# A change to a kernel

A Trainium2 kernel in Tile. Each change is traced through the code before it is run; then its result is given, and at the end why.

## The inputs

From the reference program:

~~~python
D_MODEL = 1024
BATCH = 1
SEQ = 512
DEPTH = 2
N_A = DEPTH // 2
N_B = DEPTH - N_A
POOL_WINDOWS = (2, 4, 8, 16)
N_POOL_GROUPS = len(POOL_WINDOWS)
GROUP_CH = D_MODEL // N_POOL_GROUPS
HEAD_DIM = 64
N_Q_HEADS = D_MODEL // HEAD_DIM
N_KV_HEADS = 4
Q_PER_KV = N_Q_HEADS // N_KV_HEADS
WINDOW = 128
BLOCK = 128
ROPE_THETA = 10000.0
ATTN_SCALE = 1.0 / math.sqrt(HEAD_DIM)
NEG_INF = -1e30
D_FF = 2816
CONV_WIDTH = 3
RMS_EPS = 1e-6
kernel_name = "yoco_pool_swa_sink_hybrid"
_drawn_inputs = setup_inputs
def setup_inputs(seed: int = 0) -> dict:
    key = jax.random.key(seed)
    ks = jax.random.split(key, 20)
    f32 = jnp.float32
    D, F = D_MODEL, D_FF
    HQD, HKVD = N_Q_HEADS * HEAD_DIM, N_KV_HEADS * HEAD_DIM
    def gain(k, shape):
        return 1.0 + 0.05 * jax.random.normal(k, shape, f32)
    x = jax.random.normal(ks[0], (BATCH, SEQ, D), f32)
    positions = jnp.broadcast_to(jnp.arange(SEQ, dtype=jnp.int32)[None, :], (BATCH, SEQ))
    return {
        "x": x,
        "positions": positions,
        "mix_pre_g": gain(ks[1], (DEPTH, D)),
        "mix_post_g": gain(ks[2], (DEPTH, D)),
        "pool_w": jax.random.normal(ks[3], (N_A, N_POOL_GROUPS, GROUP_CH, GROUP_CH), f32) * GROUP_CH ** -0.5,
        "pool_scale": 1.0 + 0.1 * jax.random.normal(ks[4], (N_A, D), f32),
        "kv_norm_g": gain(ks[5], (D,)),
        "w_kv": jax.random.normal(ks[6], (D, 2 * HKVD), f32) * D ** -0.5,
        "w_q": jax.random.normal(ks[7], (N_B, D, HQD), f32) * D ** -0.5,
        "w_o": jax.random.normal(ks[8], (N_B, HQD, D), f32) * HQD ** -0.5,
        "sinks": jax.random.normal(ks[9], (N_B, N_Q_HEADS), f32),
        "ffn_pre_g": gain(ks[10], (DEPTH, D)),
        "ffn_post_g": gain(ks[11], (DEPTH, D)),
        "ffn_w_in": jax.random.normal(ks[12], (DEPTH, D, 2 * F), f32) * D ** -0.5,
        "ffn_conv_w": jax.random.normal(ks[13], (DEPTH, CONV_WIDTH, 2 * F), f32) * CONV_WIDTH ** -0.5,
        "ffn_conv_b": 0.01 * jax.random.normal(ks[14], (DEPTH, 2 * F), f32),
        "ffn_w_out": jax.random.normal(ks[15], (DEPTH, F, D), f32) * F ** -0.5,
    }
def setup_inputs(seed=0):
    import zlib
    import numpy as np
    out = dict(_drawn_inputs(seed))
    spreads = {}
    factors = {'sinks': 2.681, 'ffn_conv_b': 3.54}
    for name, (base, spread) in spreads.items():
        noise = np.random.default_rng([zlib.crc32(name.encode()), seed]).standard_normal(out[name].shape)
        drawn = base * np.exp(spread * noise) if base else spread * noise
        out[name] = __import__('jax').numpy.asarray(drawn.astype(out[name].dtype))
    for name, factor in factors.items():
        out[name] = (out[name] * factor).astype(out[name].dtype)
    return out
~~~

## The kernel

This version passes the check below. Parts that the changes do not touch are left out, as marked.

~~~python
import math
from contextlib import ExitStack
import numpy as np
import concourse.bass as bass
import concourse.tile as tile
from concourse import mybir
F32 = mybir.dt.float32
F32R = mybir.dt.float32r
I32 = mybir.dt.int32
AF = mybir.ActivationFunctionType
ALU = mybir.AluOpType
PSUM = bass.MemoryType.PSUM
P = 128
S = 512
D = 1024
NB = S // P
KC = D // P
FF = 2816
NF = FF // P
NH = 16
NKV = 4
HD = 64
WINDOWS = (2, 4, 8, 16)
EPS = 1e-6
SCALE = 1.0 / math.sqrt(HD)
NEG = -1e30
THETA = 10000.0
NP = NF // 2
U_POOL = 0
U_IN = (1, 55)
U_D1 = (23, 77)
U_D2 = (34, 88)
U_K, U_V, U_Q, U_O = 45, 46, 47, 51
N_UNITS = 99
N_SLOTS = 3
W_OUT = (23, 66)
W_SHIFT = -11
C_ID = 0
C_GAIN = 128
C_LATE = C_GAIN + 24
C_MASK = C_LATE
C_FREQ = C_MASK + 256
C_CONV = C_FREQ + 32
C_END = C_CONV + 2 * 44 * 4
EDGE = max(WINDOWS)
TWO_PI = 2.0 * math.pi
MAGIC = 12582912.0
def _pieces(v, bits, n):
    out = []
    for _ in range(n - 1):
        q = 2.0 ** (math.floor(math.log2(v)) + 1 - bits)
        c = math.floor(v / q) * q
        out.append(c)
        v -= c
    out.append(float(np.float32(v)))
    return out
def build(nc, tc, ctx, a, out):
    ctx_mix = ExitStack()
    pw = ctx.enter_context(tc.tile_pool(name="pw", bufs=N_SLOTS))
    pc = ctx.enter_context(tc.tile_pool(name="pc", bufs=1))
    ps = ctx.enter_context(tc.tile_pool(name="ps", bufs=8, space=PSUM))
    pd = ctx.enter_context(tc.tile_pool(name="pd", bufs=1, space=bass.MemoryType.DRAM))
    def bank(name):
        return ps.tile([P, 512], F32, tag="ps", name=name)
    warm = pc.tile([P, P], F32, tag="t4", name="warm", bufs=3)
    nc.vector.memset(warm, 1.0)
    row = pc.tile([P, D], F32, tag="bc", name="row", bufs=2)
    nc.vector.memset(row, 0.0)
    nc.sync.dma_start(row[0:1], a["pool_scale"])
    x = [pc.tile([P, D], F32, tag="x", name=f"x{b}", bufs=4) for b in range(NB)]
    def new_xT(name):
        h = pc.tile([P, NB, KC, P], F32R, tag="xTh", name=f"xTh_{name}")
        l = pc.tile([P, NB, KC, P], F32R, tag="xTl", name=f"xTl_{name}")
        return h, l
    xT = new_xT("f0")
    for h in range(2):
        nc.sync.dma_start(x[0][:, h * 512 : (h + 1) * 512], a["x"][0][:, h * 512 : (h + 1) * 512])
    cst = pc.tile([P, C_FREQ], F32, tag="cst", name="cst")
    nc.sync.dma_start(cst[:, :C_LATE], a["cst"][:, :C_LATE])
    ident = cst[:, C_ID : C_ID + P]
    mask = cst[:, C_MASK : C_MASK + 256]
    def gain_col(which, kc):
        o = C_GAIN + which * KC + kc
        return cst[:, o : o + 1]
    convs = {}
    def load_conv(l):
        convs[l] = pc.tile([P, 44 * 4], F32, tag="conv", name=f"conv{l}")
        o = C_CONV + l * 44 * 4
        nc.sync.dma_start(convs[l], a["cst"][:, o : o + 44 * 4])
    def conv_col(l, ch, k):
        o = ch * 4 + k
        return convs[l][:, o : o + 1]
    mhalf = pc.tile([P, 1], F32, tag="mhalf", name="mhalf")
    nc.gpsimd.memset(mhalf, -0.5)
    raws, slots, homes = {}, {}, {}
    sums = [[pd.tile([P, 2048], F32, tag=f"tw{l}_{p}", name=f"tw{l}_{p}") for p in range(NP)] for l in range(2)]
    def source(i):
        for l in range(2):
            if U_D1[l] <= i < U_D1[l] + NP:
                p = i - U_D1[l]
                return [(slice(0, 512), a["ws"][W_OUT[l] + p][:, 0:512]), (slice(512, 2048), sums[l][p][:, 0:1536])]
            if U_D2[l] <= i < U_D2[l] + NP:
                p = i - U_D2[l]
                return [(slice(0, 1024), a["ws"][W_OUT[l] + p][:, 1024:2048]), (slice(1024, 1536), sums[l][p][:, 1536:2048])]
        return [(slice(0, 2048), a["ws"][i if i < U_D1[0] else i + W_SHIFT])]
    def load(i):
        if i in raws or i >= N_UNITS:
            return
        r = pw.tile([P, 2048], F32, tag="raw", name=f"raw{i}", bufs=2)
        for cols, src in source(i):
            nc.sync.dma_start(r[:, cols], src)
        raws[i] = r
    def new_slot(i):
        pool, t = homes.get(i, (pw, ""))
        return tuple(pool.tile([P, 2048], F32R, tag=n + t, name=f"{n}{i}") for n in ("wh", "wl"))
    def scale(i, q):
        load(i)
        o = C_GAIN + (1 if i >= U_Q else 2) * KC + 2 * q
        r3 = raws[i][:, q * 512 : (q + 1) * 512].rearrange("p (k c) -> p k c", k=2)
        nc.gpsimd.tensor_tensor(r3, r3, cst[:, o : o + 2].unsqueeze(2).to_broadcast([P, 2, 256]), ALU.mult)
    deferred = []
    def piece(i, q, low=None, defer=False):
        if q == 0:
            load(i)
            slots[i] = new_slot(i)
        s = slice(q * 512, (q + 1) * 512)
        r, hi, lo = raws[i][:, s], slots[i][0][:, s], slots[i][1][:, s]
        nc.scalar.copy(hi, r)
        def rest():
            (low or nc.vector).tensor_tensor(lo, r, hi.bitcast(F32), ALU.subtract)
            if q == 3:
                for k in (1, 2):
                    load(i + k)
        if defer:
            deferred.append(rest)
        else:
            rest()
    def split(i):
        if i in slots or i >= N_UNITS:
            return
        load(i)
        r = raws[i]
        if U_K <= i < U_O:
            for q in range(4):
                scale(i, q)
            for q in range(4):
                piece(i, q)
            return
        hi, lo = new_slot(i)
        w = 768 if any(u <= i < u + NP for u in U_D2) else 1024
        for h in range(2):
            s = slice(h * w, (h + 1) * w)
            nc.scalar.copy(hi[:, s], r[:, s])
            nc.vector.tensor_tensor(lo[:, s], r[:, s], hi[:, s].bitcast(F32), ALU.subtract)
        slots[i] = (hi, lo)
        for k in (1, 2):
            load(i + k)
    def ahead(i, n=N_SLOTS):
        for k in range(i, i + n):
            split(k)
    def bcast_row(ap, name):
        t = pc.tile([P, D], F32, tag="bc", name=name, bufs=2)
        nc.sync.dma_start(t, ap.partition_broadcast(P))
        return t
    def rstd_of(src, junk, name):
        ss = pc.tile([P, 4], F32, tag="ss", name=f"ss_{name}", bufs=6)
        for h in range(2):
            nc.scalar.activation(junk[:, h * 512 : (h + 1) * 512], src[h], AF.Square, scale=1.0 / math.sqrt(D),
                                 accum_out=ss[:, h : h + 1])
        return rstd_end(ss)
    def rstd_end(ss):
        nc.gpsimd.tensor_scalar(ss[:, 0:1], ss[:, 0:1], EPS, None, ALU.add)
        nc.gpsimd.tensor_tensor(ss[:, 2:3], ss[:, 0:1], ss[:, 1:2], ALU.add)
        nc.gpsimd.tensor_tensor(ss[:, 3:4], ss[:, 2:3], mhalf, ALU.pow)
        return ss[:, 3:4]
    def halves(t):
        return [t[:, h * 512 : (h + 1) * 512] for h in range(2)]
    def post_norm(b, acc, grow, name):
        t = pc.tile([P, D], F32, tag="t4", name=f"pt_{name}{b}", bufs=3)
        r = rstd_of(acc, t, f"p_{name}{b}")
        gs, ts_, xs = halves(grow), halves(t), halves(x[b])
        for h in range(2):
            nc.vector.tensor_tensor(ts_[h], acc[h], gs[h], ALU.mult)
        for h in range(2):
            nc.vector.scalar_tensor_tensor(xs[h], ts_[h], r, xs[h], ALU.mult, ALU.add)
    xna, xnr = {}, {}
    def pre_a(b):
        xna[b] = pc.tile([P, D], F32, tag="t4", name=f"xn_a{b}", bufs=3)
        xnr[b] = rstd_of(halves(x[b]), xna[b], f"n_a{b}")
    def pre_b(b):
        for h in range(2):
            nc.scalar.activation(halves(xna[b])[h], halves(x[b])[h], AF.Identity, scale=xnr[b])
    def pre_norm(b, grow, name):
        xn = pc.tile([P, D], F32, tag="t4", name=f"xn_{name}{b}", bufs=3)
        r = rstd_of(halves(x[b]), xn, f"n_{name}{b}")
        for h in range(2):
            o, i = halves(xn)[h], halves(x[b])[h]
            nc.vector.scalar_tensor_tensor(o, i, r, halves(grow)[h], ALU.mult, ALU.mult)
        return xn
    def transpose_in(b, xn, xT, name):
        for h in range(2):
            pt = bank(f"tr_{name}{b}{h}")
            for k in range(4):
                kc = h * 4 + k
                nc.tensor.transpose(pt[:, k * P : (k + 1) * P], xn[:, kc * P : (kc + 1) * P], ident)
            hi = xT[0][:, b, h * 4 : (h + 1) * 4, :].rearrange("p k t -> p (k t)")
            lo = xT[1][:, b, h * 4 : (h + 1) * 4, :].rearrange("p k t -> p (k t)")
            nc.scalar.copy(hi, pt)
            nc.vector.tensor_tensor(lo, pt, hi.bitcast(F32), ALU.subtract)
    def mm3(acc, ah, al, bh, bl, first, last):
        nc.tensor.matmul(acc, ah, bh, start=first, stop=False)
        nc.tensor.matmul(acc, ah, bl, start=False, stop=False)
        nc.tensor.matmul(acc, al, bh, start=False, stop=last)
    pm = ctx_mix.enter_context(tc.tile_pool(name="mix", bufs=1, reuse_waits="tile"))
    band = pm.tile([P, 4, 2 * P + EDGE], F32, tag="band", name="band")
# ... lines 216 to 221 left out
    post_row = bcast_row(a["mix_post_g"][0], "mpost0")
# ... lines 223 to 229 left out
    def keep_busy(n):
        for _ in range(n):
            nc.tensor.matmul(scratch[:, :P], warm, warm, start=True, stop=True)
    keep_busy(13)
    wp = pm.tile([P, 8, 256], F32, tag="wp", name="wp")
    xns, xnf = {}, {}
    def mix_norm(b):
        xm = pm.tile([P, D], F32, tag="xm", name=f"xm{b}", bufs=NB)
        r = rstd_of(halves(x[b]), xm, f"m{b}")
        for h in range(2):
            nc.vector.tensor_scalar(halves(xm)[h], halves(x[b])[h], r, None, ALU.mult)
        xns[b] = xm
    parts = [pm.tile([P, D], F32R, tag=f"row{i}", name=f"row{i}") for i in range(2)]
    one = pm.tile([P, P], F32R, tag="one", name="one")
    def mix_row():
        nc.vector.tensor_copy(one, warm)
        nc.scalar.copy(parts[0], row)
        nc.vector.tensor_tensor(parts[1], row, parts[0].bitcast(F32), ALU.subtract)
    def mix_weights():
        for h in range(2):
            for i in range(2):
                nc.tensor.matmul(scale_row[h], one, parts[i][:, h * 512 : (h + 1) * 512], start=i == 0, stop=i == 1)
        pr = raws[U_POOL]
        for c in range(8):
            g = c // 2
            nc.vector.scalar_tensor_tensor(wp[:, c, :], pr[:, c * 256 : (c + 1) * 256], gain_col(0, c),
                                           scale_row[g // 2][:, (g % 2) * 256 : (g % 2 + 1) * 256], ALU.mult, ALU.mult)
    def mix_pool(b):
        d = pm.tile([P, D], F32, tag="d", name=f"d{b}", bufs=2)
# ... lines 259 to 272 left out
    def mix_map(b, d):
        acc = [bank(f"my{b}{h}") for h in range(2)]
        for g in range(4):
            o = acc[g // 2][:, (g % 2) * 256 : (g % 2) * 256 + 256]
            for k in range(2):
                c = g * 2 + k
                nc.tensor.matmul(o, d[:, c * P : (c + 1) * P], wp[:, c, :], start=k == 0, stop=k == 1)
        return acc
    def mix_post(b, acc):
        post_norm(b, acc, post_row, "m0")
    def mix_pre(b):
        xnf[b] = pre_norm(b, pre_row, "f0")
    def mix_T(b):
        transpose_in(b, xnf[b], xT, "f0")
    def low(i, q):
        piece(i, q, nc.gpsimd)
# ... lines 289 to 321 left out
    def start0():
        yield 0, (0, 2)
        mix_T(2)
        yield 1, (0, 2), (0,)
        mix_T(3)
        ctx_mix.close()
        yield 1, (0, 2), (1,)
        ahead(U_IN[0])
        rope_tables()
        yield 0, (2, 4)
        yield 1, (2, 4)
    sin_t = pc.tile([P, NB, 32], F32, tag="sin", name="sin_t")
    cos_t = pc.tile([P, NB, 32], F32, tag="cos", name="cos_t")
    def rope_tables():
        small = pc.tile([P, 32 + 2 * NB], F32, tag="t4", name="freq", bufs=3)
# ... lines 337 to 339 left out
        rp = pc.tile([P, 4, NB, 32], F32, tag="t4", name="rope_tmp", bufs=3)
# ... lines 341 to 350 left out
        src = ang
# ... lines 352 to 358 left out
        nc.scalar.activation(sin_t, r, AF.Sin)
        nc.vector.scalar_tensor_tensor(ang, r, -1.0, r, ALU.mult, ALU.max)
        nc.vector.tensor_scalar(ang, ang, -1.0, math.pi / 2, ALU.mult, ALU.add)
        nc.scalar.activation(cos_t, ang, AF.Sin)
    def up(l, xT, j, accs, blks, sides=(0, 1)):
        hi, lo = slots[U_IN[l] + j]
        hi4 = hi.rearrange("p (k s c) -> p k s c", k=KC, s=2)
        lo4 = lo.rearrange("p (k s c) -> p k s c", k=KC, s=2)
        if j not in accs:
            accs[j] = [bank(f"u{l}_{j}_{s}") for s in range(2)]
        b0, b1 = blks
        for s in sides:
            o = accs[j][s][:, b0 * P : b1 * P].rearrange("p (b t) -> p b t", t=P)
            for k in range(KC):
                mm3(o, hi4[:, k, s, :], lo4[:, k, s, :],
                    xT[0][:, b0:b1, k, :], xT[1][:, b0:b1, k, :], k == 0, k == KC - 1)
    def ffn_start(l, xT, parts):
        accs = {}
        for j, *part in parts:
            up(l, xT, j, accs, *part)
        return accs
    def ffn(l, xT, accs, post_row):
        with tc.tile_pool(name=f"ffn{l}", bufs=1, reuse_waits="tile") as pf:
            G2 = pf.tile([P, NP, 3, 256], F32, tag="G2", name=f"G2_{l}")
            with tc.tile_pool(name=f"ffn{l}a", bufs=1, reuse_waits="tile") as p1:
                first(l, xT, accs, p1, G2)
                X, Z = pass1(l, p1, G2)
            with tc.tile_pool(name=f"ffn{l}b", bufs=1, reuse_waits="tile") as p2:
                pass2(l, p2, G2, X, Z, post_row)
    g_parts, G1s = {}, {}
    def first(l, xT, accs, p1, G2):
        G1 = G1s[l] = p1.tile([P, NP * 768 + 256], F32, tag="G1", name=f"G1_{l}")
        def w4(name, dt=F32):
            return p1.tile([P, 1024], dt, tag="w4", name=name, bufs=5)
        def conv(t, u, ch):
            nc.scalar.activation(t, u, AF.Identity, bias=conv_col(l, ch, 3), scale=conv_col(l, ch, 2))
            nc.vector.scalar_tensor_tensor(t[:, 1:], u[:, : S - 1], conv_col(l, ch, 1), t[:, 1:], ALU.mult, ALU.add)
            nc.vector.scalar_tensor_tensor(t[:, 2:], u[:, : S - 2], conv_col(l, ch, 0), t[:, 2:], ALU.mult, ALU.add)
        def act(j):
            p, odd = divmod(j, 2)
            t = w4(f"t_{l}_{j}")
            tg, tv = halves(t)
            conv(tg, accs[j][0], j)
            nc.scalar.activation(tg, tg, AF.Gelu_apprx_tanh)
            conv(tv, accs[j][1], NF + j)
            o = p * 768 + 512
            if odd:
                g, tg, tv = G2[:, p, 0:3:2, :], *(v.rearrange("p (h t) -> p h t", h=2) for v in (tg, tv))
            else:
                g = G1[:, o : o + 512]
            nc.vector.tensor_tensor(g, tg, tv, ALU.mult)
        def g_sums(p):
            o = p * 768
            s2, a11, s1 = (G1[:, o + k * 256 : o + (k + 1) * 256] for k in (1, 2, 3))
            nc.gpsimd.tensor_tensor(s1, s1, G2[:, p, 2, :], ALU.add)
            nc.gpsimd.tensor_tensor(s2, s1, a11, ALU.subtract)
            nc.gpsimd.tensor_tensor(G2[:, p, 1, :], G2[:, p, 0, :], s2, ALU.subtract)
        def w_sums(p):
            q = [w4(f"q{l}_{p}_{i}") for i in range(2)]
            for i in range(2):
                nc.sync.dma_start(q[i], a["ws"][W_OUT[l] + p][:, i * 1024 : (i + 1) * 1024])
            (b11, b12), (b21, b22) = halves(q[0]), halves(q[1])
            nc.gpsimd.tensor_tensor(b22, b22, b12, ALU.subtract)
            nc.gpsimd.tensor_tensor(b12, b12, b11, ALU.subtract)
            nc.gpsimd.tensor_tensor(b11, b11, b22, ALU.add)
            nc.gpsimd.tensor_tensor(b21, b21, b11, ALU.subtract)
            nc.sync.dma_start(sums[l][p][:, 0:1024], q[0])
            nc.sync.dma_start(sums[l][p][:, 1024:1536], b22)
            nc.sync.dma_start(sums[l][p][:, 1536:2048], b21)
        def split1(p):
            o = p * 768
            nc.vector.tensor_tensor(G1[:, o : o + 256], G2[:, p, 2, :], G1[:, o + 256 : o + 512], ALU.subtract)
            h, lo = w4(f"gh_{l}_{p}", F32R), w4(f"gl_{l}_{p}", F32R)
            nc.scalar.copy(h, G1[:, o : o + 1024])
            nc.vector.tensor_tensor(lo, G1[:, o : o + 1024], h.bitcast(F32), ALU.subtract)
            g_parts[l, 1, p] = (h, lo)
        g_parts[l, 1] = split1
        for j in range(NF):
            if j >= len(accs):
                up(l, xT, j, accs, (0, NB))
            if j % 2 == 0:
                w_sums(j // 2)
            if j == NF - 1:
                split1(0)
            act(j)
            if j % 2:
                g_sums(j // 2)
            ahead(U_IN[l] + j)
    def product(l, n, p, gq, wq, accs, is_, start, stop):
        hi, lo = slots[(U_D1, U_D2)[n - 1][l] + p]
        gh, gl = g_parts[l, n, p]
        ws = slice(wq * 512, (wq + 1) * 512)
        for i in is_:
            gs = slice(gq * 256 + i * P, gq * 256 + (i + 1) * P)
            mm3(accs[i], gh[:, gs], gl[:, gs], hi[:, ws], lo[:, ws], start, stop)
    def pass1(l, p1, G2):
        split1 = g_parts[l, 1]
        X = {q: [bank(f"dn{l}_{q}_{i}") for i in range(2)] for q in (1, 6, 5, 7)}
        of = {1: (2, 0), 6: (1, 1), 5: (3, 2), 7: (0, 3)}
        NT = 2
        for p in range(NP - NT):
            split1(p + 1)
            for q in of:
                product(l, 1, p, *of[q], X[q], (0, 1), p == 0, False)
            ahead(U_D1[l] + p)
        split1(NP - 1)
        for q in of:
            for p in range(NP - NT, NP):
                product(l, 1, p, *of[q], X[q], (0, 1), False, p == NP - 1)
        Z12 = pc.tile([P, D], F32, tag="bc", name=f"Z12_{l}", bufs=2)
        zz = pc.tile([P, 4 * D], F32, tag="xTh", name=f"Z_{l}")
        Z = {"12": halves(Z12), "21": halves(zz[:, 0:D]), "22": halves(zz[:, D : 2 * D]),
             "11": halves(zz[:, 2 * D : 3 * D]), "junk": halves(zz[:, 3 * D :])}
        return X, Z
    def pass2(l, p2, G2, X, Z, post_row):
        order = (2, 3, 0, 1)
        def split2(p):
            h, lo = (p2.tile([P, 768], F32R, tag="g3", name=f"{n}2_{l}_{p}", bufs=6) for n in ("gh", "gl"))
            g = G2[:, p, :, :].rearrange("p q t -> p (q t)")
            nc.scalar.copy(h, g)
            nc.vector.tensor_tensor(lo, g, h.bitcast(F32), ALU.subtract)
            g_parts[l, 2, p] = (h, lo)
        for p in range(NP):
            if p % 5 in (0, 4):
                homes[U_D2[l] + p] = (p2, "b" if p % 5 == 0 else "a")
        split(U_D2[l])
        split2(0)
        for i in range(2):
            nc.scalar.copy(Z["11"][i], X[1][i])
            nc.vector.tensor_tensor(Z["21"][i], Z["11"][i], X[6][i], ALU.add)
        split(U_D2[l] + 1)
        split2(1)
        for i in range(2):
            nc.vector.tensor_tensor(Z["12"][i], Z["21"][i], X[5][i], ALU.add)
        for q in (2, 3, 4):
            X[q] = [bank(f"dn{l}_{q}_{i}") for i in range(2)]
        of = {2: (0, 0), 3: (1, 1), 4: (2, 2)}
        acc = {2: X[2], 3: X[3], 4: X[4]}
        gains = halves(post_row)
        ss = {}
        def square(b, h, src, junk):
            if b not in ss:
                ss[b] = pc.tile([P, 4], F32, tag="ss", name=f"ss_p_f{l}{b}", bufs=6)
            nc.scalar.activation(junk, src, AF.Square, scale=1.0 / math.sqrt(D), accum_out=ss[b][:, h : h + 1])
        def between(p):
            if p in (1, 2):
                i = p - 1
                nc.vector.tensor_tensor(Z["22"][i], Z["12"][i], X[7][i], ALU.add)
                nc.vector.tensor_tensor(Z["21"][i], Z["21"][i], X[7][i], ALU.add)
                square(2 + i, 1, Z["22"][i], Z["junk"][i])
                nc.vector.tensor_tensor(Z["22"][i], Z["22"][i], gains[1], ALU.mult)
        NT = 3
        for p in range(NP - NT):
            split2(p + 2)
            for q in of:
                product(l, 2, p, *of[q], acc[q], (0, 1), p == 0, False)
            between(p)
            ahead(U_D2[l] + p, N_SLOTS + 2)
        split2(NP - 1)
        ahead(U_D2[l] + NP - NT, N_SLOTS + 2)
        for k, b in enumerate(order):
            i = b % 2
            for q in (4,) if b >= 2 else (3, 2):
                for p in range(NP - NT, NP):
                    product(l, 2, p, *of[q], acc[q], (i,), False, p == NP - 1)
            if b >= 2:
                t = [Z["21"][i], Z["22"][i]]
                nc.vector.tensor_tensor(t[0], t[0], X[4][i], ALU.add)
                square(b, 0, t[0], Z["junk"][i])
                nc.vector.tensor_tensor(t[0], t[0], gains[0], ALU.mult)
            else:
                t = [Z["11"][i], Z["12"][i]]
                for h in (1, 0):
                    nc.vector.tensor_tensor(t[h], t[h], X[2 + h][i], ALU.add)
                    square(b, h, t[h], Z["junk"][i])
                    nc.vector.tensor_tensor(t[h], t[h], gains[h], ALU.mult)
            r = rstd_end(ss[b])
            for h in range(2):
                xs = halves(x[b])[h]
                nc.vector.scalar_tensor_tensor(xs, t[h], r, xs, ALU.mult, ALU.add)
                if l == 1:
                    nc.sync.dma_start(out[b][:, h * 512 : (h + 1) * 512], xs)
            if l == 0:
                if k > 0:
                    pre_a(order[k - 1])
                if k > 1:
                    pre_b(order[k - 2])
    accs = ffn_start(0, xT, start0())
    post_row = bcast_row(a["ffn_post_g"][0], "fpost0")
    ffn(0, xT, accs, post_row)
    load_conv(1)
    xTa = new_xT("a")
    with tc.tile_pool(name="att", bufs=1, reuse_waits="tile") as pa:
        kT = [pa.tile([P, NKV, S], F32R, tag=f"kT{i}", name=f"kT{i}") for i in range(2)]
        V = [pa.tile([P, NB, 256], F32R, tag=f"V{i}", name=f"V{i}") for i in range(2)]
        sink = pa.tile([P, NH], F32, tag="sink", name="sink")
        nc.sync.dma_start(sink, a["sinks"][0].partition_broadcast(P))
        nsink = pa.tile([P, NH], F32, tag="nsink", name="nsink")
        nc.gpsimd.tensor_scalar(nsink, sink, -1.0, None, ALU.mult)
        tab = pa.tile([P, 1], F32, tag="tab", name="tab")
        pa.tile([P, 88], F32, tag="space1", name="space1")
        def proj(u, b, name):
            hi, lo = slots[u]
            hi3 = hi.rearrange("p (k c) -> p k c", k=KC)
            lo3 = lo.rearrange("p (k c) -> p k c", k=KC)
            acc = bank(name)
            for k in range(KC):
                mm3(acc[:, 0:256], xTa[0][:, b, k, :], xTa[1][:, b, k, :], hi3[:, k, :], lo3[:, k, :], k == 0, k == KC - 1)
            return acc
        def rotate(acc, b, name):
            q4 = acc[:, 0:256].rearrange("p (h s c) -> p h s c", h=4, s=2)
            A = pa.tile([P, 4, 2, 32], F32, tag="rA", name=f"rA_{name}", bufs=2)
            B = pa.tile([P, 4, 2, 32], F32, tag="rB", name=f"rB_{name}", bufs=2)
            q8 = acc[:, 0:256].rearrange("p (h c) -> p h c", c=32)
            cb = cos_t[:, b, :].unsqueeze(1).to_broadcast([P, 8, 32])
            sb = sin_t[:, b, :].unsqueeze(1).to_broadcast([P, 8, 32])
            nc.vector.tensor_tensor(A.rearrange("p h s c -> p (h s) c"), q8, cb, ALU.mult)
            nc.vector.tensor_tensor(B.rearrange("p h s c -> p (h s) c"), q8, sb, ALU.mult)
            nc.gpsimd.tensor_tensor(A[:, :, 0, :], A[:, :, 0, :], B[:, :, 1, :], ALU.subtract)
            nc.gpsimd.tensor_tensor(A[:, :, 1, :], A[:, :, 1, :], B[:, :, 0, :], ALU.add)
            return A.rearrange("p h s c -> p h (s c)")
        def k_block(b):
            R = rotate(proj(U_K, b, f"kp{b}"), b, f"k{b}")
            st = pa.tile([P, 4, 2, HD], F32, tag="st", name=f"kst{b}", bufs=3)
            nc.scalar.copy(st, R.unsqueeze(2).to_broadcast([P, 4, 2, HD]))
            return st
        def k_T(b, st):
            pt = bank(f"kt{b}")
            for h in range(4):
                nc.tensor.transpose(pt[:, h * P : (h + 1) * P], st[:, h, :, :].rearrange("p s c -> p (s c)"), ident)
            hi, lo = (kT[i][:, :, b * P : (b + 1) * P] for i in range(2))
            pv = pt.rearrange("p (h t) -> p h t", h=4)
            nc.scalar.copy(hi, pv)
            nc.vector.tensor_tensor(lo, pv, hi.bitcast(F32), ALU.subtract)
        def v_block(b):
            acc = proj(U_V, b, f"vp{b}")
            nc.scalar.copy(V[0][:, b, :], acc[:, 0:256])
            nc.vector.tensor_tensor(V[1][:, b, :], acc[:, 0:256], V[0][:, b, :].bitcast(F32), ALU.subtract)
        def q_proj(g, b):
            return proj(U_Q + g, b, f"qp{g}{b}")
        def q_parts(g, b, R):
            st = pa.tile([P, 4, 2, HD], F32R, tag="st", name=f"qst{g}{b}", bufs=3)
            nc.scalar.copy(st[:, :, 0, :], R)
            return st
        def q_low(st, R):
            nc.gpsimd.tensor_tensor(st[:, :, 1, :], R, st[:, :, 0, :].bitcast(F32), ALU.subtract)
        def q_T(g, b, st):
            pt = bank(f"qt{g}{b}")
            for h in range(4):
                nc.tensor.transpose(pt[:, h * P : (h + 1) * P],
                                    st[:, h, :, :].rearrange("p s c -> p (s c)").bitcast(F32), ident)
            qT = pa.tile([P, 512], F32R, tag="qT", name=f"qT{g}{b}", bufs=2)
            nc.scalar.copy(qT, pt)
            return qT
        def scores(g, b, qT, between):
# ... lines 614 to 617 left out
            Pt = pc.tile([P, 4, 256], F32, tag="t4", name=f"P{g}{b}", bufs=3)
            st = pa.tile([P, 3, 4], F32, tag="stat", name=f"stat{g}{b}", bufs=3)
# ... lines 620 to 643 left out
        def sink_exp(st):
            nc.scalar.activation(st[:, 2, :], st[:, 2, :], AF.Exp)
        def add_sink(st):
            nc.gpsimd.tensor_tensor(st[:, 1, :], st[:, 1, :], st[:, 2, :], ALU.add)
        def normalise(Pt, st, w):
            dn = st[:, 1, :]
            nc.vector.reciprocal(dn, dn)
            for h in range(4):
                eng = nc.gpsimd if h == 3 else nc.vector
                eng.tensor_scalar(Pt[:, h, 0:w], Pt[:, h, 0:w], dn[:, h : h + 1], None, ALU.mult)
        def p_T(g, b, Pt):
            nk = 1 if b == 0 else 2
            res = []
            for i in range(nk):
# ... lines 658 to 660 left out
                hi = pa.tile([P, 512], F32R, tag="PTh", name=f"PTh{g}{b}{i}", bufs=4)
                lo = pa.tile([P, 512], F32R, tag="PTl", name=f"PTl{g}{b}{i}", bufs=4)
                nc.scalar.copy(hi, pt)
                nc.vector.tensor_tensor(lo, pt, hi.bitcast(F32), ALU.subtract)
                res.append((hi, lo))
            return res
        o32 = {}
        def pv(g, b, PT):
            nk = len(PT)
            acc = bank(f"pv{g}{b}")
            cs = slice((g // 2) * P, (g // 2 + 1) * P)
            for i in range(nk):
                kb = b + 1 - nk + i
                mm3(acc, V[0][:, kb, cs], V[1][:, kb, cs], PT[i][0], PT[i][1], i == 0, i == nk - 1)
            key = (g // 2, b)
            if key not in o32:
                o32[key] = pa.tile([P, 512], F32, tag="o32", name=f"o32_{g // 2}{b}", bufs=8)
            rs = slice((g % 2) * HD, (g % 2 + 1) * HD)
            nc.scalar.copy(o32[key][rs], acc[rs])
        kst = {}
        homes[U_Q + 1] = homes[U_O + 2] = (pa, "c")
        transpose_in(2, xna[2], xTa, "a")
        pre_b(0)
        pre_a(1)
        kst[2] = k_block(2)
        v_block(2)
        transpose_in(3, xna[3], xTa, "a")
        pre_b(1)
        kst[3] = k_block(3)
        transpose_in(0, xna[0], xTa, "a")
        v_block(3)
        k_T(2, kst[2])
        kst[0] = k_block(0)
        transpose_in(1, xna[1], xTa, "a")
        k_T(3, kst[3])
        split(U_Q)
        nc.scalar.activation(tab, mhalf, AF.Exp)
        v_block(0)
        split(U_Q + 1)
        kst[1] = k_block(1)
        v_block(1)
        acc, xnf = {}, {}
        def o_split(pair, b):
            t = o32[pair, b]
            if pair:
                hi, lo = (pa.tile([P, 512], F32R, tag=n, name=f"{n}o{b}", bufs=4) for n in ("PTh", "PTl"))
            else:
                hl = pc.tile([P, D], F32R, tag="bc", name=f"o_parts{b}", bufs=2)
                hi, lo = halves(hl)
            nc.scalar.copy(hi, t)
            nc.vector.tensor_tensor(lo, t, hi.bitcast(F32), ALU.subtract)
            return hi, lo
        def o_proj(pair, b, o, hs=(0, 1)):
            hi, lo = o
            for h in hs:
                if pair == 0:
                    acc.setdefault(b, []).append(bank(f"op{b}{h}"))
                for i in range(4):
                    wh, wl = slots[U_O + pair * 2 + i // 2]
                    ns = slice((i % 2) * 1024 + h * 512, (i % 2) * 1024 + (h + 1) * 512)
                    mm3(acc[b][h], hi[:, i * P : (i + 1) * P], lo[:, i * P : (i + 1) * P], wh[:, ns], wl[:, ns],
                        pair == 0 and i == 0, pair == 1 and i == 3)
        steps = [(g, b) for g in range(NKV) for b in range(NB)]
        rot, qst, qTs, Ps, PTs = {}, {}, {}, {}, {}
        n_s = len(steps)
        todo = [[(U_Q + 2 + i // 4, i % 4)] for i in range(8)]
# ... lines 727 to 731 left out
        def q_rot(i):
            g, b = steps[i]
            return rotate(rot[i], b, f"q{g}{b}")
        pa.tile([P, 80], F32, tag="space2", name="space2")
        rot[0] = q_proj(*steps[0])
        R = q_rot(0)
# ... lines 738 to 740 left out
        R = q_rot(1)
# ... lines 742 to 748 left out
        for i in range(n_s + 3):
            if i + 2 < n_s:
                R = q_rot(i + 2)
            if i < n_s:
                for k, t in enumerate(todo[i]):
                    piece(*t, nc.gpsimd if k and i < n_s - 3 else nc.vector, defer=True)
                def between():
                    if i + 1 < n_s:
                        qTs[i + 1] = q_T(*steps[i + 1], qst[i + 1])
                    if i + 2 < n_s:
                        qst[i + 2] = q_parts(*steps[i + 2], R)
# ... lines 760 to 786 left out
        post_row = bcast_row(a["mix_post_g"][1], "mpost1")
        pre_row = bcast_row(a["ffn_pre_g"][1], "fpre1")
        xT = new_xT("f1")
# ... lines 790 to 801 left out
    def start1():
        transpose_in(2, xnf[2], xT, "f1")
        yield 0, (0, 2)
        transpose_in(3, xnf[3], xT, "f1")
        ahead(U_IN[1])
        yield 1, (0, 2)
        yield 0, (2, 4)
        yield 1, (2, 4)
    post_row = bcast_row(a["ffn_post_g"][1], "fpost1")
    accs = ffn_start(1, xT, start1())
    ffn(1, xT, accs, post_row)
def _band():
    s = np.arange(P)[:, None]
    t = np.arange(P)[None, :]
    out = []
    for w in WINDOWS:
        inside = (s <= t) & (s > t - w)
        diag = np.where(inside, 1.0 / w, 0.0) - (s == t)
        sub = np.where(s - P > t - w, 1.0 / w, 0.0)
        first = np.where(inside, 1.0 / np.minimum(t + 1, w), 0.0) - (s == t)
        out.append(np.concatenate([diag, sub[:, :EDGE], first], axis=1))
    return np.stack(out, axis=1).astype(np.float32)
def _constants():
    qi = np.arange(P)[:, None]
    kj = np.arange(2 * P)[None, :]
    rel = P + qi - kj
    mask = np.where((rel >= 0) & (rel < P), 0.0, NEG).astype(np.float32)
    freq = np.float32(1.0) / np.power(np.float32(THETA), np.arange(0, HD, 2, dtype=np.float32) / np.float32(HD))
    freq = np.broadcast_to(freq.astype(np.float32), (P, HD // 2))
    return np.eye(P, dtype=np.float32), mask, freq
def _layout(i):
    def cols(v):
        return v.reshape(KC, P).T
    conv = np.concatenate([i["ffn_conv_w"], i["ffn_conv_b"][:, None]], axis=1)
    conv = conv.reshape(2, 4, 2 * NF, P).transpose(3, 0, 2, 1).reshape(P, -1)
    ident, mask, freq = _constants()
    gains = [cols(i["mix_pre_g"][0]), cols(i["mix_pre_g"][1]), cols(i["kv_norm_g"])]
    cst = np.concatenate([ident] + gains + [mask, freq, conv], axis=1)
    def w_in(l):
        return i["ffn_w_in"][l].reshape(KC, P, 2, NF, P).transpose(3, 1, 0, 2, 4).reshape(NF, P, 2048)
    def w_out(l):
        return i["ffn_w_out"][l].reshape(NF // 2, 2, P, D).transpose(0, 2, 1, 3).reshape(NF // 2, P, 2048)
    def rows(w):
        return w.reshape(KC, P, -1, 256).transpose(2, 1, 0, 3).reshape(-1, P, 2048)
# ... lines 846 to 848 left out
    ws = np.concatenate([pool, w_in(0), w_out(0), rows(i["w_kv"]), rows(i["w_q"][0]), w_o, w_in(1), w_out(1)])
# ... lines 850 to 861 left out
ORDERED = {mybir.EngineType.PE, mybir.EngineType.Activation, mybir.EngineType.DVE, mybir.EngineType.Pool}
def kernel(**inputs):
# ... lines 864 to 867 left out
    for name, v in _layout({k: np.asarray(v) for k, v in inputs.items()}).items():
        v = np.ascontiguousarray(v)
        arrays[f"in_{name}_dram"] = v
        aps[name] = nc.dram_tensor(f"in_{name}_dram", v.shape, mybir.dt.from_np(v.dtype), kind="ExternalInput").ap()
    out = nc.dram_tensor("out_0_dram", (NB, P, D), F32, kind="ExternalOutput").ap()
# ... lines 873 to 878 left out
~~~

## The check

Each version is built for the chip and then run in the instruction-level simulator with its race detector on. The run must end, and the outputs must be finite and agree with the reference within bounds. A version can fail by a data race, a semaphore race, a deadlock, NaN or inf, wrong values, a read of memory that it has not written, or a refusal by the build. The simulator fills memory that was never written with NaN and refuses most reads of bytes that still belong to an earlier tile. Tile gives a tile its slot at its first write; tiles of one tag take their slots in the order in which the code first writes them, while other ready work may be reordered; a deadlock over slots is found when the kernel is built.

## Change 1, to the kernel above

~~~diff
--- before.py
+++ after.py
@@ -27,14 +27,15 @@
 THETA = 10000.0
 NP = NF // 2
 U_POOL = 0
-U_IN = (1, 55)
-U_D1 = (23, 77)
-U_D2 = (34, 88)
-U_K, U_V, U_Q, U_O = 45, 46, 47, 51
-N_UNITS = 99
+U_IN = (1, 53)
+U_D1 = (23, 75)
+U_D2 = (34, 86)
+U_D3 = (37, 89)
+U_K, U_V, U_Q, U_O = 43, 44, 45, 49
+N_UNITS = 95
 N_SLOTS = 3
 W_OUT = (23, 66)
-W_SHIFT = -11
+W_SHIFT = -9
 C_ID = 0
 C_GAIN = 128
 C_LATE = C_GAIN + 24
@@ -93,26 +94,47 @@
     mhalf = pc.tile([P, 1], F32, tag="mhalf", name="mhalf")
     nc.gpsimd.memset(mhalf, -0.5)
     raws, slots, homes = {}, {}, {}
-    sums = [[pd.tile([P, 2048], F32, tag=f"tw{l}_{p}", name=f"tw{l}_{p}") for p in range(NP)] for l in range(2)]
+    def dram(name, n, dt=F32):
+        return pd.tile([P, n], dt, tag=name, name=name)
+    sums = [[dram(f"t{l}_{p}", 1536) for p in range(NP)] for l in range(2)]
+    sums4 = [[dram(f"t4_{l}_{m}", 2048) for m in range(3)] for l in range(2)]
+    ready = {i: [dram(f"{n}{i}", 2048) for n in ("hi", "lo")] for i in (U_K, U_V, U_Q, U_Q + 1)}
     def source(i):
         for l in range(2):
-            if U_D1[l] <= i < U_D1[l] + NP:
+            if U_D1[l] <= i < U_D2[l]:
                 p = i - U_D1[l]
-                return [(slice(0, 512), a["ws"][W_OUT[l] + p][:, 0:512]), (slice(512, 2048), sums[l][p][:, 0:1536])]
-            if U_D2[l] <= i < U_D2[l] + NP:
-                p = i - U_D2[l]
-                return [(slice(0, 1024), a["ws"][W_OUT[l] + p][:, 1024:2048]), (slice(1024, 1536), sums[l][p][:, 1536:2048])]
-        return [(slice(0, 2048), a["ws"][i if i < U_D1[0] else i + W_SHIFT])]
+                return 2048, [(0, a["ws"][W_OUT[l] + p][:, 0:512]), (512, sums[l][p][:, :])]
+            if U_D2[l] <= i < U_D3[l]:
+                m = i - U_D2[l]
+                n = min(NP - 4 * m, 4) * 512
+                return n, [(0, sums4[l][m][:, 0:n])]
+            if U_D3[l] <= i < U_D3[l] + 6:
+                m = i - U_D3[l]
+                q = range(2 * m, min(2 * m + 2, NP))
+                return len(q) * 1024, [((p % 2) * 1024, a["ws"][W_OUT[l] + p][:, 1024:2048]) for p in q]
+        return 2048, [(0, a["ws"][i if i < U_D1[0] else i + W_SHIFT])]
     def load(i):
-        if i in raws or i >= N_UNITS:
+        if i in raws or i in ready or i >= N_UNITS:
             return
         r = pw.tile([P, 2048], F32, tag="raw", name=f"raw{i}", bufs=2)
-        for cols, src in source(i):
-            nc.sync.dma_start(r[:, cols], src)
+        for o, src in source(i)[1]:
+            nc.sync.dma_start(r[:, o : o + src.shape[1]], src)
         raws[i] = r
     def new_slot(i):
         pool, t = homes.get(i, (pw, ""))
         return tuple(pool.tile([P, 2048], F32R, tag=n + t, name=f"{n}{i}") for n in ("wh", "wl"))
+    def prepare(i, h):
+        r = pc.tile([P, 1024], F32, tag="t4", name=f"r{i}_{h}", bufs=3)
+        hi = pc.tile([P, 1024], F32R, tag="t4", name=f"h{i}_{h}", bufs=3)
+        s = slice(h * 1024, (h + 1) * 1024)
+        nc.sync.dma_start(r, a["ws"][i + W_SHIFT][:, s])
+        for k in range(4):
+            c = slice(k * 256, (k + 1) * 256)
+            g = gain_col(1 if i >= U_Q else 2, h * 4 + k)
+            nc.scalar.activation(hi[:, c], r[:, c], AF.Identity, scale=g)
+            nc.vector.scalar_tensor_tensor(r[:, c].bitcast(F32R), r[:, c], g, hi[:, c].bitcast(F32), ALU.mult, ALU.subtract)
+        nc.sync.dma_start(ready[i][0][:, s], hi.bitcast(F32))
+        nc.sync.dma_start(ready[i][1][:, s], r)
     def scale(i, q):
         load(i)
         o = C_GAIN + (1 if i >= U_Q else 2) * KC + 2 * q
@@ -138,6 +160,13 @@
     def split(i):
         if i in slots or i >= N_UNITS:
             return
+        if i in ready:
+            slots[i] = new_slot(i)
+            for t, src in zip(slots[i], ready[i]):
+                nc.sync.dma_start(t.bitcast(F32), src)
+            for k in (1, 2):
+                load(i + k)
+            return
         load(i)
         r = raws[i]
         if U_K <= i < U_O:
@@ -147,9 +176,10 @@
                 piece(i, q)
             return
         hi, lo = new_slot(i)
-        w = 768 if any(u <= i < u + NP for u in U_D2) else 1024
-        for h in range(2):
-            s = slice(h * w, (h + 1) * w)
+        n = source(i)[0]
+        w = min(n, 1024) if n != 1536 else 768
+        for o in range(0, n, w):
+            s = slice(o, o + w)
             nc.scalar.copy(hi[:, s], r[:, s])
             nc.vector.tensor_tensor(lo[:, s], r[:, s], hi[:, s].bitcast(F32), ALU.subtract)
         slots[i] = (hi, lo)
@@ -382,9 +412,9 @@
             G2 = pf.tile([P, NP, 3, 256], F32, tag="G2", name=f"G2_{l}")
             with tc.tile_pool(name=f"ffn{l}a", bufs=1, reuse_waits="tile") as p1:
                 first(l, xT, accs, p1, G2)
-                X, Z = pass1(l, p1, G2)
+                X = pass1(l)
             with tc.tile_pool(name=f"ffn{l}b", bufs=1, reuse_waits="tile") as p2:
-                pass2(l, p2, G2, X, Z, post_row)
+                pass2(l, p2, G2, X, post_row)
     g_parts, G1s = {}, {}
     def first(l, xT, accs, p1, G2):
         G1 = G1s[l] = p1.tile([P, NP * 768 + 256], F32, tag="G1", name=f"G1_{l}")
@@ -424,7 +454,7 @@
             nc.gpsimd.tensor_tensor(b21, b21, b11, ALU.subtract)
             nc.sync.dma_start(sums[l][p][:, 0:1024], q[0])
             nc.sync.dma_start(sums[l][p][:, 1024:1536], b22)
-            nc.sync.dma_start(sums[l][p][:, 1536:2048], b21)
+            nc.sync.dma_start(sums4[l][p // 4][:, (p % 4) * 512 : (p % 4 + 1) * 512], b21)
         def split1(p):
             o = p * 768
             nc.vector.tensor_tensor(G1[:, o : o + 256], G2[:, p, 2, :], G1[:, o + 256 : o + 512], ALU.subtract)
@@ -438,116 +468,168 @@
                 up(l, xT, j, accs, (0, NB))
             if j % 2 == 0:
                 w_sums(j // 2)
-            if j == NF - 1:
-                split1(0)
+            if j >= NF - 2:
+                split1(j - (NF - 2))
             act(j)
+            if l == 0 and 3 <= j < 11:
+                prepare((U_K, U_V, U_Q, U_Q + 1)[(j - 3) // 2], (j - 3) % 2)
             if j % 2:
                 g_sums(j // 2)
             ahead(U_IN[l] + j)
-    def product(l, n, p, gq, wq, accs, is_, start, stop):
-        hi, lo = slots[(U_D1, U_D2)[n - 1][l] + p]
-        gh, gl = g_parts[l, n, p]
-        ws = slice(wq * 512, (wq + 1) * 512)
+    def product(unit, w, g, go, acc, is_, start, stop):
+        hi, lo = slots[unit]
+        ws = slice(w, w + 512)
         for i in is_:
-            gs = slice(gq * 256 + i * P, gq * 256 + (i + 1) * P)
-            mm3(accs[i], gh[:, gs], gl[:, gs], hi[:, ws], lo[:, ws], start, stop)
-    def pass1(l, p1, G2):
+            gs = slice(go + i * P, go + (i + 1) * P)
+            mm3(acc[i], g[0][:, gs], g[1][:, gs], hi[:, ws], lo[:, ws], start, stop)
+    def pass1(l):
         split1 = g_parts[l, 1]
         X = {q: [bank(f"dn{l}_{q}_{i}") for i in range(2)] for q in (1, 6, 5, 7)}
-        of = {1: (2, 0), 6: (1, 1), 5: (3, 2), 7: (0, 3)}
+        of = {1: (0, 512), 6: (512, 256), 5: (1024, 768), 7: (1536, 0)}
         NT = 2
+        def make(q, p):
+            w, go = of[q]
+            product(U_D1[l] + p, w, g_parts[l, 1, p], go, X[q], (0, 1), p == 0, p == NP - 1)
         for p in range(NP - NT):
-            split1(p + 1)
+            split1(p + 2)
             for q in of:
-                product(l, 1, p, *of[q], X[q], (0, 1), p == 0, False)
+                make(q, p)
             ahead(U_D1[l] + p)
-        split1(NP - 1)
         for q in of:
             for p in range(NP - NT, NP):
-                product(l, 1, p, *of[q], X[q], (0, 1), False, p == NP - 1)
+                make(q, p)
+        return X
+    def pass2(l, p2, G2, X, post_row):
         Z12 = pc.tile([P, D], F32, tag="bc", name=f"Z12_{l}", bufs=2)
-        zz = pc.tile([P, 4 * D], F32, tag="xTh", name=f"Z_{l}")
-        Z = {"12": halves(Z12), "21": halves(zz[:, 0:D]), "22": halves(zz[:, D : 2 * D]),
-             "11": halves(zz[:, 2 * D : 3 * D]), "junk": halves(zz[:, 3 * D :])}
-        return X, Z
-    def pass2(l, p2, G2, X, Z, post_row):
-        order = (2, 3, 0, 1)
-        def split2(p):
-            h, lo = (p2.tile([P, 768], F32R, tag="g3", name=f"{n}2_{l}_{p}", bufs=6) for n in ("gh", "gl"))
-            g = G2[:, p, :, :].rearrange("p q t -> p (q t)")
-            nc.scalar.copy(h, g)
-            nc.vector.tensor_tensor(lo, g, h.bitcast(F32), ALU.subtract)
-            g_parts[l, 2, p] = (h, lo)
-        for p in range(NP):
-            if p % 5 in (0, 4):
-                homes[U_D2[l] + p] = (p2, "b" if p % 5 == 0 else "a")
-        split(U_D2[l])
-        split2(0)
+        Z11 = pc.tile([P, D], F32, tag="t4", name=f"Z11_{l}", bufs=3)
+        Z2 = pc.tile([P, 4 * D], F32, tag="xTh", name=f"Z2_{l}")
+        Z = {"11": halves(Z11), "12": halves(Z12), "21": halves(Z2[:, 0:D]), "22": halves(Z2[:, D : 2 * D])}
+        gains = halves(post_row)
+        G = {}
+        def split2(n, m):
+            k = min(4 if n == 2 else 2, NP - (4 if n == 2 else 2) * m)
+            h, lo = (p2.tile([P, 1024], F32R, tag="g", name=f"{c}{n}_{l}_{m}", bufs=5) for c in ("gh", "gl"))
+            if n == 2:
+                g = G2[:, 4 * m : 4 * m + k, 2, :]
+                o = [t[:, : k * 256].rearrange("p (k t) -> p k t", t=256) for t in (h, lo)]
+            else:
+                g = G2[:, 2 * m : 2 * m + k, 0:2, :].rearrange("p k q t -> p k (q t)")
+                o = [t[:, : k * 512].rearrange("p (k t) -> p k t", t=512) for t in (h, lo)]
+            nc.scalar.copy(o[0], g)
+            nc.vector.tensor_tensor(o[1], g, o[0].bitcast(F32), ALU.subtract)
+            G[n, m] = (h, lo)
+        homes[U_D2[l] + 1] = homes[U_D3[l] + 2] = homes[U_D3[l] + 5] = (p2, "x")
+        homes[U_D3[l]] = homes[U_D3[l] + 4] = (p2, "y")
+        todo = [(2, 0), (2, 1), (2, 2), *((3, m) for m in range(6))]
+        def soon(k):
+            if k < len(todo):
+                n, m = todo[k]
+                split((U_D2 if n == 2 else U_D3)[l] + m)
+                split2(n, m)
+            elif k < len(todo) + 2 and l == 0:
+                split(U_K + k - len(todo))
+        def add(z, i, q):
+            nc.vector.tensor_tensor(Z[z][i], Z[z][i], X[q][i], ALU.add)
+        soon(0)
         for i in range(2):
             nc.scalar.copy(Z["11"][i], X[1][i])
             nc.vector.tensor_tensor(Z["21"][i], Z["11"][i], X[6][i], ALU.add)
-        split(U_D2[l] + 1)
-        split2(1)
+        soon(1)
         for i in range(2):
             nc.vector.tensor_tensor(Z["12"][i], Z["21"][i], X[5][i], ALU.add)
-        for q in (2, 3, 4):
+        for q in (4, 2, 3):
             X[q] = [bank(f"dn{l}_{q}_{i}") for i in range(2)]
-        of = {2: (0, 0), 3: (1, 1), 4: (2, 2)}
-        acc = {2: X[2], 3: X[3], 4: X[4]}
-        gains = halves(post_row)
-        ss = {}
-        def square(b, h, src, junk):
+        ss, rs = {}, {}
+        def square(z, i, q):
+            b, h = i + (2 if z[0] == "2" else 0), int(z[1]) - 1
             if b not in ss:
                 ss[b] = pc.tile([P, 4], F32, tag="ss", name=f"ss_p_f{l}{b}", bufs=6)
-            nc.scalar.activation(junk, src, AF.Square, scale=1.0 / math.sqrt(D), accum_out=ss[b][:, h : h + 1])
-        def between(p):
-            if p in (1, 2):
-                i = p - 1
-                nc.vector.tensor_tensor(Z["22"][i], Z["12"][i], X[7][i], ALU.add)
-                nc.vector.tensor_tensor(Z["21"][i], Z["21"][i], X[7][i], ALU.add)
-                square(2 + i, 1, Z["22"][i], Z["junk"][i])
-                nc.vector.tensor_tensor(Z["22"][i], Z["22"][i], gains[1], ALU.mult)
-        NT = 3
-        for p in range(NP - NT):
-            split2(p + 2)
-            for q in of:
-                product(l, 2, p, *of[q], acc[q], (0, 1), p == 0, False)
-            between(p)
-            ahead(U_D2[l] + p, N_SLOTS + 2)
-        split2(NP - 1)
-        ahead(U_D2[l] + NP - NT, N_SLOTS + 2)
-        for k, b in enumerate(order):
-            i = b % 2
-            for q in (4,) if b >= 2 else (3, 2):
-                for p in range(NP - NT, NP):
-                    product(l, 2, p, *of[q], acc[q], (i,), False, p == NP - 1)
-            if b >= 2:
-                t = [Z["21"][i], Z["22"][i]]
-                nc.vector.tensor_tensor(t[0], t[0], X[4][i], ALU.add)
-                square(b, 0, t[0], Z["junk"][i])
-                nc.vector.tensor_tensor(t[0], t[0], gains[0], ALU.mult)
-            else:
-                t = [Z["11"][i], Z["12"][i]]
-                for h in (1, 0):
-                    nc.vector.tensor_tensor(t[h], t[h], X[2 + h][i], ALU.add)
-                    square(b, h, t[h], Z["junk"][i])
-                    nc.vector.tensor_tensor(t[h], t[h], gains[h], ALU.mult)
+            nc.scalar.activation(X[q][i], Z[z][i], AF.Square, scale=1.0 / math.sqrt(D), accum_out=ss[b][:, h : h + 1])
+        def gain(z, i):
+            nc.vector.tensor_tensor(Z[z][i], Z[z][i], gains[int(z[1]) - 1], ALU.mult)
+        def update(b):
             r = rstd_end(ss[b])
             for h in range(2):
                 xs = halves(x[b])[h]
-                nc.vector.scalar_tensor_tensor(xs, t[h], r, xs, ALU.mult, ALU.add)
+                nc.vector.scalar_tensor_tensor(xs, Z[f"{b // 2 + 1}{h + 1}"][b % 2], r, xs, ALU.mult, ALU.add)
                 if l == 1:
                     nc.sync.dma_start(out[b][:, h * 512 : (h + 1) * 512], xs)
+        def then(f, b):
             if l == 0:
-                if k > 0:
-                    pre_a(order[k - 1])
-                if k > 1:
-                    pre_b(order[k - 2])
+                f(b)
+        for m in range(3):
+            for p in range(4 * m, min(4 * m + 4, NP)):
+                product(U_D2[l] + m, (p % 4) * 512, G[2, m], (p % 4) * 256, X[4], (0, 1), p == 0, p == NP - 1)
+            soon(m + 2)
+            if m < 2:
+                nc.vector.tensor_tensor(Z["22"][m], Z["12"][m], X[7][m], ALU.add)
+                add("21", m, 7)
+                square("22", m, 7)
+        of = {3: (512, 256), 2: (0, 0)}
+        def make(q, p, is_):
+            w, go = of[q]
+            o = p % 2
+            product(U_D3[l] + p // 2, o * 1024 + w, G[3, p // 2], o * 512 + go, X[q], is_, p == 0, p == NP - 1)
+        NT = 3
+        for p in range(NP - NT):
+            for q in of:
+                make(q, p, (0, 1))
+            if p == 0:
+                for i in range(2):
+                    add("21", i, 4)
+                    square("21", i, 4)
+                for i in range(2):
+                    gain("22", i)
+                    gain("21", i)
+            if p == 1:
+                update(2)
+                then(pre_a, 2)
+            if p == 2:
+                update(3)
+                then(pre_a, 3)
+            if p == 3:
+                then(pre_b, 2)
+            if p == 4:
+                then(pre_b, 3)
+                then(to_attention, 2)
+            if p == 6:
+                then(to_attention, 3)
+            if p % 2:
+                soon(p // 2 + 5)
+        for k in (9, 10):
+            soon(k)
+        for i in range(2):
+            for q in of:
+                for p in range(NP - NT, NP):
+                    make(q, p, (i,))
+        add("12", 0, 3)
+        square("12", 0, 3)
+        add("11", 0, 2)
+        square("11", 0, 2)
+        gain("12", 0)
+        gain("11", 0)
+        add("12", 1, 3)
+        square("12", 1, 3)
+        update(0)
+        then(pre_a, 0)
+        gain("12", 1)
+        add("11", 1, 2)
+        square("11", 1, 2)
+        gain("11", 1)
+        then(pre_b, 0)
+        update(1)
+        then(pre_a, 1)
+        then(pre_b, 1)
     accs = ffn_start(0, xT, start0())
     post_row = bcast_row(a["ffn_post_g"][0], "fpost0")
+    nxt = {}
+    def to_attention(b):
+        if "xT" not in nxt:
+            nxt["xT"] = new_xT("a")
+        transpose_in(b, xna[b], nxt["xT"], "a")
     ffn(0, xT, accs, post_row)
     load_conv(1)
-    xTa = new_xT("a")
+    xTa = nxt["xT"]
     with tc.tile_pool(name="att", bufs=1, reuse_waits="tile") as pa:
         kT = [pa.tile([P, NKV, S], F32R, tag=f"kT{i}", name=f"kT{i}") for i in range(2)]
         V = [pa.tile([P, NB, 256], F32R, tag=f"V{i}", name=f"V{i}") for i in range(2)]
@@ -679,22 +761,17 @@
             nc.scalar.copy(o32[key][rs], acc[rs])
         kst = {}
         homes[U_Q + 1] = homes[U_O + 2] = (pa, "c")
-        transpose_in(2, xna[2], xTa, "a")
-        pre_b(0)
-        pre_a(1)
         kst[2] = k_block(2)
+        kst[3] = k_block(3)
         v_block(2)
-        transpose_in(3, xna[3], xTa, "a")
-        pre_b(1)
-        kst[3] = k_block(3)
-        transpose_in(0, xna[0], xTa, "a")
+        k_T(2, kst[2])
+        to_attention(0)
         v_block(3)
-        k_T(2, kst[2])
-        kst[0] = k_block(0)
-        transpose_in(1, xna[1], xTa, "a")
         k_T(3, kst[3])
+        to_attention(1)
         split(U_Q)
         nc.scalar.activation(tab, mhalf, AF.Exp)
+        kst[0] = k_block(0)
         v_block(0)
         split(U_Q + 1)
         kst[1] = k_block(1)
~~~

### Trace

1. Hunks in order.
- Constants: D2 becomes 3 units, D3 gets 6, and everything after them is renumbered.
- `sums` shrinks to 1536 columns. `sums4` and `ready` are new DRAM tiles.
- `source` returns a width plus (offset, source) pairs, and `load` skips `ready`.
- `prepare` uses two `t4` tiles and stores K, V, Q0 and Q1 already split.
- `split` gains a DMA path and variable widths.
- `w_sums` stores b21 into `sums4`.
- `first` calls `split1` for 0 and 1, and calls `prepare` at j=3..10.
- `product`, `pass1` and `pass2` are rewritten: tags `g` (5), `x`, `y`, `t4`, `bc`, `xTh`, PSUM tag `ps`.
- `to_attention` moves transposes of blocks 2 and 3 into pass2. The start of attention is reordered.

2. Indices. D1 is 23..33, D2 34..36, D3 37..42, K=43, V=44, Q 45..48, O 49..52, IN[1] 53..74, D1[1] 75..85, D2[1] 86..88 and D3[1] 89..94, so 95 units. In `ws`: pool 0, w_in 1..22, w_out 23..33, kv 34..35, q 36..39, o 40..43, w_in(1) 44..65, w_out(1) 66..76. 43-9=34 and 53-9=44 both match, as does `W_OUT[1]`=66.

3. Widths. D2 m=0,1 give 2048 and m=2 gives 3*512=1536, so w=768 and two trips. D3 m=5 covers only p=10, so 1024 columns and one trip. `sums4[l][2]` is written at 0:1536 by p=8,9,10 and read at 0:1536. Nothing unwritten is read. `load` of unit 34 is traced at the end of pass1, after all `w_sums` calls.

4. Product operands. A D1 unit holds b11, b11', b12', b22' at 0, 512, 1024, 1536, the same order as before. The old map (2,0),(1,1),(3,2),(0,3) becomes (0,512),(512,256),(1024,768),(1536,0), equal pair by pair. X4 used G2 part 2 with b21', and now uses column `(p%4)*512` with `(p%4)*256`. X2 and X3 use raw b21 and b22 at `o*1024` plus 0 or 512, with G2 parts 0 and 1 at `o*512` plus 0 or 256. For p=10, o=0 and k=1, so 512 columns of `g` are written and 512 read. Start is at p=0 and stop at p=10 for each bank, and each bank has one group, so no `first_mm` clears another group's bits.

5. Does `split1` clobber G1? Block 0 of p is block 3 of p-1, so `split1(p)` must follow the read by `split1(p-1)`. Calls are traced 0 at j=20, 1 at j=21, then 2..10. `split1(1)` reads blocks finished by `g_sums(1)` at j=3, and `split1(10)` comes after `g_sums(10)`. The order holds.

6. Slots of `w4`, 5 of them. At j=20: q, q, h0, l0, t20 make five. At j=21: h1 and l1 take the q slots once their stores land, and t21 takes t20's: h0,l0,h1,l1,t21. In pass1 p=0, `split1(2)` comes before the products: h2 takes t21's slot, but l2 has none until h0 or l0 is released. Is that a cycle?

7. Release of h0/l0 needs the products of p=0 on PE. They need unit 23 (split in `first`), h0, l0, and banks freed by `act`, all traced before l2. None needs l2 or a later vector instruction. Tile may issue other ready work, so PE runs p=0, then l2 gets its slot. At p=8, l10 waits for p=8 products, which need only `split1(8)`. No cycle, only a wait.

8. Slots of weights in pass2. pw holds 31,32,33 at the end of `ahead`. 34 takes 31's, 35 goes to x, 36 takes 32's after pass1, 37 goes to y, 38 takes 33's, 39 takes x after 35, 40 takes 34's, 41 takes y after p=1, 42 takes x after p=5. 43 takes 36's and 44 takes 38's, both finished, and U_Q takes 40's. Each `soon` is traced after the last use it awaits and before its first consumer: unit 41 at p=5, used at p=8; 42 at p=7, used at p=10.

9. Slots of `g`, 5. (2,0),(2,1) hold four. (2,2) comes after m=0 products and needs two of three free. Later each `soon` finds three free, since one pair at most is still live before it takes its own. `raw` with 2 slots: each split loads at most i+2 and the ready units are skipped, so none stays occupied by K or V.

10. PSUM. X1,6,5,7 use eight banks. Reads of X1, X6, X5 free six for X4, X3, X2. X7 is read by two adds per i, then `square` overwrites it as junk; X4 likewise at p=0. ScalarE may write fp32 to PSUM, and the adds take one PSUM input each, as the Trainium skill's PSUM page requires. At p=4 four banks are free for two blocks of transposes while X2 and X3 stay open.

11. Values in Z. Z21=X1+X6, Z12=Z21+X5, Z22=Z12+X7, Z21+=X7+X4, Z12+=X3, Z11+=X2, as in the old code. Squares precede gains for every part, and both columns of `ss[b]` are written before `rstd_end`: block 2 at m=0 and p=0, block 0 by the two squares before `update(0)`.

12. Does `new_xT("a")` collide with Z2 in the single `xTh` slot? Z2 is last read in `update(3)` at p=2; xTh_a is first written at p=4. Z11 stays in `t4` to `update(1)` and xna[2], xna[3] fill the other two. xna[0] takes xna[2]'s slot, whose last reader is traced at p=4, and xna[1] takes xna[3]'s, last read at p=6. `bc` holds post_row and Z12. `prepare` needs only two `t4` slots at once.

13. `prepare`. Half h uses gains `h*4+k` on 256 columns each, the kc order of `rows`; K and V use gain 2, Q gain 1. `hi` is rounded to F32R, and `r` becomes r*g-hi through an F32R view. Both halves of both DRAM tiles are stored at j=3..10, and first read at `soon(9)`. Tile tracks these tiles, so the reading DMA waits for the stores. The Trainium skill's DMA page says a float32r destination always casts and casting needs GpSimd; `t.bitcast(F32)` and `hi.bitcast(F32)` keep both ends F32, so sync is legal.

14. Would the build refuse F32R matmul operands that a DMA wrote under an F32 view? The Trainium skill does not say. The bytes are already rounded, so values are right.

15. Space. p2: 5*4096+4*8192=53248 bytes, up from 51200, but p1 in the same place takes 34816+20480=55296. The peak stays.

16. Attention start. K, V, blocks 2 and 3 of xTa exist before `k_block(2)`. `to_attention(0)` and `(1)` precede `k_block(0)` and `(1)`. `st` has 3 slots: kst2 and kst3 are released by `k_T` before kst0 and kst1. Units U_Q+2 on go through `piece`, and are not in `ready`. The hidden lines with `ORDERED` are unchanged and not judged.

17. Weighing. No certain fault appears. The riskiest accesses are l2 in `w4`, closed by the products of p=0 depending on nothing traced after it, and the DMA-written F32R slots, closed for values by the F32R write in `prepare`. What remains is a possible builder rule on F32R producers. The forecast is that the version passes.

Verdict before the run: it passes the check (chance of passing: 77 in 100).

### Result

The version passed the check.

## Why change 1 passed

A near version deadlocked:

~~~text
DeadlockException: Deadlock detected!
Tile raw48_3465 (needed by I-3466, InstDMACopy from kernel.py::121) is waiting for a slot of tag 'raw' of pool 'pw' (bufs=2); all of that tag's slots are held by raw42_2987, raw47_3398.
Tile xTh_a_3055 (needed by I-3062, InstTensorCopy from kernel.py::238) is waiting for a slot of tag 'xTh' of pool 'pc' (bufs=1); all of that tag's slots are held by Z_0_2773.
If the tiles on a line above must be live at the same time, raise bufs= for their tag or give some of them another tag.
  line 950, in kernel: with tile.TileContext(nc, schedule_with_timeline_sim=True) as tc:
~~~

From that version to this one:

~~~diff
--- before.py
+++ after.py
@@ -502,6 +502,7 @@
     def pass2(l, p2, G2, X, post_row):
         Z12 = pc.tile([P, D], F32, tag="bc", name=f"Z12_{l}", bufs=2)
-        zz = pc.tile([P, 4 * D], F32, tag="xTh", name=f"Z_{l}")
-        Z = {"11": halves(zz[:, 0:D]), "12": halves(Z12), "21": halves(zz[:, D : 2 * D]), "22": halves(zz[:, 2 * D : 3 * D])}
+        Z11 = pc.tile([P, D], F32, tag="t4", name=f"Z11_{l}", bufs=3)
+        Z2 = pc.tile([P, 4 * D], F32, tag="xTh", name=f"Z2_{l}")
+        Z = {"11": halves(Z11), "12": halves(Z12), "21": halves(Z2[:, 0:D]), "22": halves(Z2[:, D : 2 * D])}
         gains = halves(post_row)
         G = {}
@@ -565,5 +566,4 @@
                 add("21", m, 7)
                 square("22", m, 7)
-        soon(5)
         of = {3: (512, 256), 2: (0, 0)}
         def make(q, p, is_):
@@ -596,6 +596,6 @@
                 then(to_attention, 3)
             if p % 2:
-                soon(p // 2 + 6)
-        for k in (10, 11):
+                soon(p // 2 + 5)
+        for k in (9, 10):
             soon(k)
         for i in range(2):
~~~

The tightest place is the single `xTh` slot in layer 0. `to_attention(2)` at p=4 first writes `xTh_a`, with the `transpose_in` copy, while pass2 is still running.

The slot is free by then because `Z2` holds only "21" and "22", last read by `update(3)` at p=2. "11" lives until `update(1)` after the loop, and the line `Z11 = pc.tile([P, D], F32, tag="t4", ...)` keeps it elsewhere.

In the near version "11" lay in `zz`, tag `xTh`. The message shows this: `xTh_a_3055` waits for a slot held by `Z_0_2773`. `Z_0` could be released only after `add("11", i, 2)`, which needs X2 finished through p=10. Those products need unit 42.

`raw42_2987` is still held, so its split had not completed. Likely its scalar copies stood behind the blocked copy I-3062; `ORDERED` suggests this, but its use is left out. `raw48_3465` is then a consequence.

The deciding rule comes from the stated Tile behaviour and the message: with `bufs=1`, a tile gets its slot only after every reader of the earlier tile. Those readers must not depend on work behind the new tile's first write.

On a chip. No chip run of this version is shown, and a pass in the simulator leaves that open.

The trace in hindsight. Step 12 decided it: "Z2 is last read in `update(3)` at p=2; xTh_a is first written at p=4", with Z11 in `t4`.

Step 3 says load of unit 34 is "at the end of pass1". It is traced at p=7 of trips 0..8, when `split(32)` loads i+2; all `w_sums` calls still precede it. Step 7 says p=8 products "need only `split1(8)`". They also read weight unit 31, split at p=6, so no cycle follows.

The result settles steps 6 and 7 on `w4`, and step 14: the builder accepted F32R operands filled by a DMA through an F32 view. Step 17 named l2 and the F32R slots as riskiest, not `xTh`. Step 16 touches attention lines partly left out.

To carry over. When a change moves a tile's first write into an earlier phase and its tag has one slot, list every view of the tile now holding that slot. Check that the last reader of each view depends on nothing queued behind the new write.
